# A change to a kernel

A Trainium2 kernel in raw Bass. Each change is traced through the code before it is run; then its result is given, and at the end why.

## The inputs

From the reference program:

~~~python
D_MODEL = 1024
BATCH = 1
SEQ = 256
DEPTH = 1
ML_HEADS = 4
ML_HEAD_DIM = 256
ML_W = ML_HEADS * ML_HEAD_DIM
ML_CHUNK = 64
SC_W = D_MODEL
CONV_K = 3
SB_HEADS = 16
SB_HEAD_DIM = 64
SB_W = SB_HEADS * SB_HEAD_DIM
SB_BLOCK = 128
N_BRANCH = 3
D_FF = 4 * D_MODEL
EPS = 1e-6
SPLIT_SIZES = (ML_W, ML_W, ML_W, ML_W, ML_HEADS, ML_HEADS,
               SC_W, SC_W, SC_W,
               SB_W, SB_W, SB_W,
               D_MODEL, D_MODEL, D_MODEL)
N_IN = sum(SPLIT_SIZES)
LRU_WIDTH = D_MODEL // 4
LRU_BLOCKS = 4
LRU_BLOCK_W = LRU_WIDTH // LRU_BLOCKS
LRU_CONV = 4
LRU_C = 8.0
GLA_HEADS = 4
GLA_DV = (D_MODEL // 4) // GLA_HEADS
GLA_DK = GLA_DV // 2
GLA_GATE_RANK = 16
GLA_TAU = 16.0
GLA_CHUNK = 64
MOBA_HEADS = 8
MOBA_DH = (D_MODEL // 2) // MOBA_HEADS
MOBA_BLOCK = 256
MOBA_TOPK = 3
MOBA_Q_CHUNK = 128
REL_BUCKETS = 32
REL_MAX_DIST = 128
D_FF_2 = -(-8 * D_MODEL // (3 * 256)) * 256
GLA_QK_W = GLA_HEADS * GLA_DK
GLA_V_W = GLA_HEADS * GLA_DV
RMS_EPS = 1e-6
def setup_inputs(seed=0):
    out = dict(first_inputs(seed))
    for name, value in second_inputs(seed + 1).items():
        if name != "x":
            out[name + "_2"] = value
    return out
def setup_inputs(seed=0):
    import zlib
    import numpy as np
    out = dict(_drawn_inputs(seed))
    spreads = {}
    factors = {'ml_norm_g': 4.042,
     'post_mix_norm_2': 3.472,
     'pre_ffn_norm_2': 3.398,
     'post_ffn_norm_2': 17.692,
     'lru_conv_b_2': 2.773,
     'lru_ba_2': 64.0,
     'lru_bx_2': 58.444,
     'gla_gate_b_2': 8.0,
     'gla_norm_2': 5.184,
     'rel_bias_2': 2.998}
    for name, (base, spread) in spreads.items():
        noise = np.random.default_rng([zlib.crc32(name.encode()), seed]).standard_normal(out[name].shape)
        drawn = base * np.exp(spread * noise) if base else spread * noise
        out[name] = __import__('jax').numpy.asarray(drawn.astype(out[name].dtype))
    for name, factor in factors.items():
        out[name] = (out[name] * factor).astype(out[name].dtype)
    return out
~~~

## The kernel

This version passes the check below. Parts that the changes do not touch are left out, as marked.

~~~python
from contextlib import ExitStack
import concourse.bass as bass
import concourse.mybir as mybir
F32 = mybir.dt.float32
F32R = mybir.dt.float32r
ALU = mybir.AluOpType
ACT = mybir.ActivationFunctionType
AX = mybir.AxisListType
P = 128
T = 256
TT = T // P
D = 1024
KD = D // P
NG = 512
UK = 4
EPS = 1e-6
MASKED = -1e30
ML_H, ML_D = 4, 256
# ... lines 19 to 28 left out
LRU_W, LRU_TAPS, LRU_C = 256, 4, 8.0
GLA_H, GLA_DK, GLA_DV, GLA_RANK, GLA_CHUNK, GLA_TAU = 4, 32, 64, 16, 64, 16.0
MB_H, MB_D = 8, 64
# ... lines 32 to 34 left out
C2_LRU = 0
# ... lines 36 to 42 left out
GELU_C = 2.0 * (2.0 / 3.141592653589793) ** 0.5
# ... lines 44 to 54 left out
def plan_groups():
# ... lines 56 to 73 left out
    halves("out", "w_out", 0, "xT", "tok")
    for j in range(D_FF // NG):
        g.append((f"up{j}", "w_up", [(j * NG, NG)], KD, "xT", "feat"))
# ... lines 77 to 84 stand in the diff
    g.append(("mqk1", w2, [(C2_MQ + 2 * P, 2 * P), (C2_MK + 2 * P, 2 * P)], KD, "xT", "feat"))
    halves("mix", "w_out_2", 0, "y2T", "tok")
# ... lines 87 to 90 left out
GROUPS = plan_groups()
G_AT = {grp[0]: n for n, grp in enumerate(GROUPS)}
UNITS = [(n, k, min(UK, grp[3] - k)) for n, grp in enumerate(GROUPS) for k in range(0, grp[3], UK)]
# ... lines 94 to 110 left out
def reads_before(n, eng):
    return sum(eng in readers(GROUPS[m][0]) for m in range(n + 1))
# ... lines 113 to 115 left out
TURN_AT = {}
_b = 0
for _name, _k, _ in TURNS:
    TURN_AT[_name] = _b
# ... lines 120 to 122 left out
U_IF = 1
# ... lines 124 to 130 stand in the diff
        return (stack or ctx).enter_context(nc.sbuf_tensor(name, shape, dt))
# ... lines 132 to 139 left out
    tok = sb("tok", [P, TT, D])
# ... lines 141 to 204 left out
    two = ExitStack()
    y2T_hi = sb("y2T_hi", [P, KD, T], F32R, stack=two)
    y2T_lo = sb("y2T_lo", [P, KD, T], F32R, stack=two)
    gain_b = sb("gain_b", [P, D], stack=two)
# ... lines 209 to 212 left out
    mixed = sb("mixed", [P, TT, D], stack=area)
    area.close()
    LC = LRU_W // P
# ... lines 216 to 223 stand in the diff
    mb_inv = sb("mb_inv", [P, MB_H, TT], stack=two)
    GD = GLA_H * GLA_DV
    gv = sb("gv", [P, TT, GD + GLA_RANK], stack=two)
    gqk = sb("gqk", [P, 2, T], stack=two)
# ... lines 228 to 231 left out
    gla = sb("gla", [P, 6, T], stack=two)
# ... lines 233 to 240 left out
    lruT = sb("lruT", [P, 2 * LC, T + LRU_TAPS - 1], stack=two)
# ... lines 242 to 245 left out
    M = [ctx.enter_context(nc.psum_tensor(f"m{i}", [P, NG], F32)) for i in range(4)]
    landed = [sem(f"landed{i}") for i in range(LANDS)]
    x_in, rows_in, con_in, small_in, gain_in, late_in = (
        sem(n) for n in ("x_in", "rows_in", "con_in", "small_in", "gain_in", "late_in"))
    tab_out, copies_out, bias_in, stored = (sem(n) for n in ("tab_out", "copies_out", "bias_in", "stored"))
    hi_ready, lo_ready, units_done = sem("hi_ready"), sem("lo_ready"), sem("units_done")
    read_act, read_dve = sem("read_act"), sem("read_dve")
    turned, turn_hi, turn_lo = sem("turned"), sem("turn_hi"), sem("turn_lo")
    sq_act, sq_dve, rstd_ready = sem("sq_act"), sem("sq_dve"), sem("rstd_ready")
    norm_act, norm_dve = sem("norm_act"), sem("norm_dve")
    act_step, dve_step, pool_step = sem("act_step"), sem("dve_step"), sem("pool_step")
# ... lines 257 to 271 left out
    mb_s, mb_logit, mb_max_ready, mb_e, mb_pt, mb_p, mb_av, mb_y = (
        sem(n) for n in ("mb_s", "mb_logit", "mb_max_ready", "mb_e", "mb_pt", "mb_p", "mb_av", "mb_y"))
    g_sets, glr_turned, glr_ready, g_gate, g_ln, g_min, g_cum, g_exp, g_qk, g_at, g_atc, g_atm = (
        sem(n) for n in ("g_sets", "glr_turned", "glr_ready", "g_gate", "g_ln", "g_min", "g_cum", "g_exp",
                         "g_qk", "g_at", "g_atc", "g_atm"))
    kl_turned, kl_ready, g_kv, g_state, g_o, g_osq, g_oss, g_rs, g_y, g_sig = (
        sem(n) for n in ("kl_turned", "kl_ready", "g_kv", "g_state", "g_o", "g_osq", "g_oss", "g_rs", "g_y",
                         "g_sig"))
    l_conv, l_gates, l_sig, l_exp, l_m2, l_mult, l_y, l_hi, l_lo, l_gin, l_gel, l_lam, l_sp, l_spn = (
# ... lines 281 to 290 left out
    def _(sp):
# ... lines 292 to 296 left out
        def load(u):
            n, k, m = UNITS[u]
            _, weight, segs, *_ = GROUPS[n]
            if u >= LANDS:
                sp.wait_ge(lo_ready, u - LANDS + 1)
            at = 0
# ... lines 303 to 308 left out
        for u in range(NU):
            load(u)
            if u == 0:
                sp.dma_start(w_if[:], dram["w_in"][:, C_IF:C_IF + 2 * ML_H].rearrange(
                    "(k p) n -> p k n", p=P)).then_inc(small_in, 16)
                sp.dma_start(b_if[:], dram["b_if"].to_broadcast([P, 2 * ML_H])).then_inc(small_in, 16)
                sp.dma_start(hot[:], dram["hot"]).then_inc(small_in, 16)
                sp.dma_start(sel[:], dram["sel"]).then_inc(small_in, 16)
                sp.dma_start(rel33[0:BUCKETS, :], dram["rel_bias_2"]).then_inc(small_in, 16)
            if u == 2:
                sp.wait_ge(tab_ready, 1)
                sp.dma_start(by_distance.rearrange("a (h j) -> (a h) j", h=MB_H), tab[:]).then_inc(tab_out, 16)
            if u == SB0:
                sp.wait_ge(tab_out, 16)
                sp.dma_start(by_query, by_distance.to_broadcast([P, MB_H * 2 * T])).then_inc(copies_out, 16)
            if u == FIRST_U["up1"]:
                sp.wait_ge(turn_lo, TURN_AT["merged"] + 4)
                sp.wait_ge(turn_hi, TURN_AT["merged"] + 4)
                sp.dma_start(gain_a[:], dram["norm_final_g"].to_broadcast([P, D])).then_inc(gain_in, 16)
            if u == B2 + 1:
                sp.wait_ge(x_done, 1)
                sp.dma_start(gw2[:], dram["gla_gate_w2_2"]).then_inc(late_in, 16)
                for i, name in enumerate(("lru_wa_2", "lru_wx_2")):
# ... lines 332 to 338 stand in the diff
                sp.dma_start(bias[:, :, 0:P], bass.AP(by_query.tensor, T - 1, [[row, P], [2 * T, MB_H], [1, P]])
                             ).then_inc(bias_in, 16)
                sp.dma_start(bias[:, :, P:3 * P],
                             bass.AP(by_query.tensor, T - 1 - P, [[row, P], [2 * T, MB_H], [1, T]])
# ... lines 343 to 354 stand in the diff
        def lhs_of(act):
            return {"xT": (xT_hi, xT_lo), "ysbT": (ysbT_hi, ysbT_lo), "ymlT": (ymlT_hi, ymlT_lo),
                    "yscT": (yscT_hi, yscT_lo), "aT": (aT_hi, aT_lo), "y2T": (y2T_hi, y2T_lo),
                    "a2T": (a2T_hi, a2T_lo)}[act]
        def turned_ready(stage, tiles):
            pe.wait_ge(turn_hi, TURN_AT[stage] + (tiles + 1) // 2)
            pe.wait_ge(turn_lo, TURN_AT[stage] + (tiles + 1) // 2)
        def wait_operand(name, act, k1):
# ... lines 363 to 379 left out
            elif k1 <= 2 * LC:
                pe.wait_ge(l_hi, 1)
                pe.wait_ge(l_lo, 1)
# ... lines 383 to 389 stand in the diff
            w, s = width(n), u % PARTS
            if k0 == 0 and n >= 2:
                for eng, seen in (("act", read_act), ("dve", read_dve)):
                    if eng in readers(GROUPS[n - 2][0]):
                        pe.wait_ge(seen, reads_before(n - 2, eng))
            pe.wait_ge(hi_ready, u + 1)
# ... lines 396 to 403 stand in the diff
                    for t in range(TT):
                        to = acc[:, n % 2, t, 0:w]
                        ts = slice(t * P, (t + 1) * P)
                        mm(to, xh[:, k0 + k, ts], whi[:, s, k, 0:w], start=first, stop=False)
                        mm(to, xh[:, k0 + k, ts], wlo[:, s, k, 0:w], start=False, stop=False)
                        last = mm(to, xl[:, k0 + k, ts], whi[:, s, k, 0:w], start=False, stop=end)
                else:
                    for c in range(w // P):
                        to = acc[:, n % 2, c // 2, (c % 2) * T:(c % 2 + 1) * T]
                        cs = slice(c * P, (c + 1) * P)
                        mm(to, whi[:, s, k, cs], xh[:, k0 + k, :], start=first and c % 2 == 0, stop=False,
                           skip_group_check=True)
                        mm(to, whi[:, s, k, cs], xl[:, k0 + k, :], start=False, stop=False,
                           skip_group_check=True)
                        last = mm(to, wlo[:, s, k, cs], xh[:, k0 + k, :], start=False, stop=end,
                                  skip_group_check=True)
            last.then_inc(units_done, 1)
        def turn(stage, src, col0=0, bank=0):
            _, kk, _ = [s for s in TURNS if s[0] == stage][0]
            if TURN_AT[stage]:
                pe.wait_ge(turn_hi, TURN_AT[stage])
                pe.wait_ge(turn_lo, TURN_AT[stage])
            for b in range(kk // 2):
                for i in range(2):
                    for t in range(TT):
                        k = 2 * b + i
                        last = nc.tensor.transpose(M[bank + b][:, (i * TT + t) * P:(i * TT + t + 1) * P],
                                                   src[:, t, col0 + k * P:col0 + (k + 1) * P], ident)
                last.then_inc(turned, 1)
# ... lines 433 to 483 left out
        def if_cols():
            pe.wait_ge(scans_ready, 1)
            for i, row in enumerate((i_row, bm_row)):
                for t in range(TT):
                    at = (i * TT + t) * ML_H
# ... lines 489 to 491 left out
        def ml_scores(h):
            s, b = M[2 * (h % 2)], M[2 * (h % 2) + 1]
            if h < 2:
                pe.wait_ge(sb_a, SB_H)
                pe.wait_ge(sb_y, SB_H)
                pe.wait_ge(read_dve, reads_before(G_AT["mlv1"], "dve"))
# ... lines 498 to 505 left out
        def ml_values(h):
# ... lines 507 to 514 left out
            mm(b[:, T + 1:T + 2], w[:, P:T], ones, start=True, stop=False)
# ... lines 516 to 526 stand in the diff
            mm(s[:, 0:P], q[:, 0:P], k[:, 0:P], start=True, stop=True)
            mm(s[:, P:3 * P], q[:, P:T], k, start=True, stop=True).then_inc(mb_s, 1)
        def mb_turn(h):
            pe.wait_ge(mb_e, h + 1)
# ... lines 531 to 542 stand in the diff
            mm(o[:, MB_D:2 * MB_D], p[:, T:3 * P], mbv[:, 1, v], start=False, stop=True).then_inc(mb_av, 1)
        def gla_rank():
            pe.wait_ge(read_dve, reads_before(G_AT["gv"], "dve"))
            pe.wait_ge(turn_hi, TURN_AT["gla"])
            pe.wait_ge(turn_lo, TURN_AT["gla"])
            for t in range(TT):
                last = nc.tensor.transpose(M[0][0:GLA_RANK, t * P:(t + 1) * P], gv[:, t, GD:GD + GLA_RANK], ident)
            last.then_inc(glr_turned, 1)
        def gla_gate():
            pe.wait_ge(late_in, LATE)
            pe.wait_ge(glr_ready, 1)
# ... lines 554 to 559 stand in the diff
                    hs = slice(h * GLA_DK, (h + 1) * GLA_DK)
                    last = mm(M[h][:, ts], kd[hs, ts], qd[hs, ts], start=True, stop=True)
            last.then_inc(g_at, 1)
        def gla_keys():
            pe.wait_ge(g_atc, 1)
            for t in range(TT):
                last = nc.tensor.transpose(M[3][:, t * P:(t + 1) * P], kl[:, t * P:(t + 1) * P], ident)
# ... lines 567 to 573 stand in the diff
                          start=True, stop=True)
            last.then_inc(g_kv, 1)
        def gla_values():
# ... lines 577 to 588 left out
                              skip_group_check=True)
# ... lines 590 to 596 stand in the diff
                        bs = slice(64 * b, 64 * b + 64)
                        last = mm(M[2 * i + b][bs, c * T:(c + 1) * T], wab[bs, i, c, :], lw[bs, 0, c, :],
                                  start=True, stop=True)
            last.then_inc(l_gates, 1)
# ... lines 601 to 605 left out
        mm(M[1][0:MB_H, :], rel33[:, :], hot[:, :], start=True, stop=True).then_inc(tab_done, 1)
        pe.wait_ge(vecs_ready, 1)
# ... lines 608 to 622 stand in the diff
            if name == "out0" and first_k:
                pe.wait_ge(read_dve, reads_before(G_AT["psc1"], "dve"))
                turn("merged", tok)
            if name == "up0" and first_k:
                norm_turn("h2", 2)
            if name == "gv" and first_k:
# ... lines 629 to 635 stand in the diff
                if_rows()
# ... lines 637 to 650 left out
            if u == TURN_SB:
                pe.wait_ge(sb_y, SB_H)
                pe.wait_ge(ml_y, ML_H)
                turn("ysb", tok)
            if u == TURN_ML:
# ... lines 656 to 688 stand in the diff
        activate = nc.scalar.activation
        def link(ins):
            steps[0] += 1
            ins.then_inc(act_step, 1)
            act.wait_ge(act_step, steps[0])
        def split(u):
# ... lines 695 to 701 left out
            activate(whi[:, u % PARTS, 0:m, 0:w], land[:, u % LANDS, 0:m, 0:w], ACT.Copy).then_inc(hi_ready, 1)
        def square(j, src):
            activate(tok[:, 0, :], src[:, 0, :], ACT.Square, accum_out=squares[:, j, 0:1]).then_inc(sq_act, 1)
        def scale(j, src, count):
            act.wait_ge(rstd_ready, j + 1)
            activate(tok[:, 0, :], src[:, 0, :], ACT.Copy, scale=rstd[:, j, 0:1]).then_inc(norm_act, 1)
        def turn_split(stage, hi, k_to=0, bank=0):
            _, kk, gain = [s for s in TURNS if s[0] == stage][0]
            for b in range(kk // 2):
                act.wait_ge(turned, TURN_AT[stage] + b + 1)
                if gain is None:
                    last = activate(hi[:, k_to + 2 * b:k_to + 2 * b + 2, :],
                                    M[bank + b][:, :].rearrange("p (k t) -> p k t", k=2), ACT.Copy)
# ... lines 715 to 721 stand in the diff
            act.wait_ge(units_done, LAST_U[name] + 1)
# ... lines 723 to 741 left out
        def ml_squares(h):
# ... lines 743 to 746 left out
            last.then_inc(ml_ss, 1)
# ... lines 748 to 754 stand in the diff
        def mb_weights(h):
            act.wait_ge(mb_pt, h + 1)
            if h >= 2:
                act.wait_ge(mb_av, h - 1)
            activate(mbp[:, h % 2], M[2][:, 0:3 * P], ACT.Copy).then_inc(mb_p, 1)
        def gla_logs():
# ... lines 761 to 764 left out
            activate(gla[:, 0], gla[:, 0], ACT.Ln, bias=1.0).then_inc(g_ln, 1)
        def gla_exps():
            act.wait_ge(g_cum, 1)
            activate(gla[:, 3], gla[:, 1], ACT.Exp).then_inc(g_exp, 1)
            activate(gla[:, 4], gla[:, 1], ACT.Exp, scale=-1.0).then_inc(g_exp, 1)
            activate(gla[:, 5], gla[:, 2], ACT.Exp).then_inc(g_exp, 1)
# ... lines 771 to 780 left out
        def lru_log():
            lam = vecs[:, V_AT["lru_lambda_2"]:V_AT["lru_lambda_2"] + LC]
            link(activate(lamb[:, 0], lam, ACT.Abs))
            activate(lamb[:, 1], lamb[:, 0], ACT.Exp, scale=-1.0).then_inc(l_lam, 1)
        def lru_sigmoids():
            act.wait_ge(l_gates, 1)
            for i, (at, name) in enumerate(((1, "lru_ba_2"), (2, "lru_bx_2"))):
                for c in range(LC):
                    for b in range(2):
                        bs = slice(64 * b, 64 * b + 64)
                        last = activate(lw[bs, at, c, :], M[2 * i + b][bs, c * T:(c + 1) * T], ACT.Sigmoid,
# ... lines 792 to 798 stand in the diff
            for c in range(LC):
                activate(lw[:, 3, c, :], lw[:, 1, c, :], ACT.Exp, scale=lamb[:, 6, c:c + 1])
            for c in range(LC):
                last = activate(lw[:, 4, c, :], lw[:, 1, c, :], ACT.Tanh, scale=lamb[:, 7, c:c + 1])
            last.then_inc(l_exp, 1)
        def lru_root():
            act.wait_ge(l_m2, 1)
            activate(lw[:, 4], lw[:, 6], ACT.Sqrt).then_inc(l_mult, 1)
# ... lines 807 to 817 stand in the diff
        activate(w_if_hi[:], w_if[:], ACT.Copy).then_inc(if_hi, 1)
        scale(0, x_tok, 1)
        act.wait_ge(tab_done, 1)
        activate(tab[:, :], M[1][0:MB_H, :], ACT.Copy).then_inc(tab_ready, 1)
        split(0)
        act.wait_ge(vecs_ready, 1)
        turn_split("x", xT_hi)
        split(1)
        for u in range(NU):
# ... lines 827 to 832 stand in the diff
                link(activate(e_row[:, :], f_row[:, :], ACT.Abs))
                link(activate(e_row[:, :], e_row[:, :], ACT.Exp, scale=-1.0))
                activate(e_row[:, :], e_row[:, :], ACT.Ln, bias=1.0).then_inc(e_ready, 1)
            if u == U_IF + 6:
                act.wait_ge(cols_turned, 1)
                act.wait_ge(c_ready, 1)
                activate(floor_col[:].rearrange("p t h -> p (t h)"), M[2][:, TT * ML_H:2 * TT * ML_H], ACT.Exp,
                         scale=-1.0).then_inc(floor_ready, 1)
# ... lines 841 to 850 left out
            if ends and name[:3] == "mlo":
                j = int(name[3])
                product_done(name)
                activate(mlo[:, :, j * NG:(j + 1) * NG], acc[:, n % 2], ACT.Exp, scale=-1.0).then_inc(read_act, 1)
            if ends and name[:3] in ("gsb", "gml", "gsc"):
                product_done(name)
                if name != "gsb0":
                    act.wait_ge(read_dve, reads_before(n - 1, "dve"))
                activate(gate[:], acc[:, n % 2], ACT.Sigmoid).then_inc(read_act, 1)
# ... lines 860 to 863 left out
            if ends and name[:3] == "scb":
                j = int(name[3])
                act.wait_ge(read_dve, reads_before(n, "dve"))
                activate(yscT_hi[:, 4 * j:4 * j + 4, :], conv[:], ACT.Copy).then_inc(ysc_hi, 1)
            if ends and name == "psc1":
                turn_split("merged", xT_hi)
            if ends and name == "out1":
                act.wait_ge(read_dve, reads_before(n, "dve"))
# ... lines 872 to 882 left out
            if ends and name == "down1":
                act.wait_ge(read_dve, reads_before(n, "dve"))
                square(2, x_tok)
                act.wait_ge(x_done, 1)
# ... lines 887 to 919 stand in the diff
                act.wait_ge(x_done, 2)
                square(5, x_tok)
                scale(5, x_tok, 4)
                turn_split("h4", xT_hi)
            if ends and name[:2] == "gu":
                j = int(name[2:])
                product_done(name)
                activate(sig2[:, j % 2, :], acc[:, n % 2, 0, :], ACT.Sigmoid).then_inc(sig2_ready, 1)
                act.wait_ge(read_dve, reads_before(n, "dve"))
                activate(a2T_hi[:, 2 * j:2 * j + 2, :].rearrange("p a b -> p (a b)"), act2[:, j % 2, :],
                         ACT.Copy).then_inc(act2_hi, 1)
            if ends and name == "dn1":
                act.wait_ge(read_dve, reads_before(n, "dve"))
                square(6, mixed)
    @block.vector
    def _(dve):
        v = nc.vector
        steps = [0]
        def link(ins):
            steps[0] += 1
            ins.then_inc(dve_step, 1)
            dve.wait_ge(dve_step, steps[0])
# ... lines 942 to 953 left out
        def scale(j, src):
            dve.wait_ge(rstd_ready, j + 1)
            v.tensor_scalar(tok[:, 1, :], src[:, 1, :], rstd[:, j, 1:2], None, ALU.mult).then_inc(norm_dve, 1)
        def turn_split(stage, hi, lo, k_to=0, bank=0):
            _, kk, gain = [s for s in TURNS if s[0] == stage][0]
            for b in range(kk // 2):
                dve.wait_ge(turn_hi, TURN_AT[stage] + b + 1)
                ks = slice(k_to + 2 * b, k_to + 2 * b + 2)
                if gain is None:
                    last = v.tensor_tensor(lo[:, ks, :], M[bank + b][:, :].rearrange("p (k t) -> p k t", k=2),
                                           hi[:, ks, :].bitcast(F32), ALU.subtract)
# ... lines 965 to 971 stand in the diff
        def product_done(name):
            dve.wait_ge(units_done, LAST_U[name] + 1)
        def sb_softplus(h):
            dve.wait_ge(sb_log, h + 1)
            w = sbw[:, h % 2]
            v.scalar_tensor_tensor(out=w, in0=M[h % 2][:, 0:3 * P], scalar=0.0, in1=w, op0=ALU.max,
                                   op1=ALU.add).then_inc(sb_t, 1)
# ... lines 979 to 1001 left out
        def conv_taps(j):
            for tap in reversed(range(CONV_K)):
                for i in range(4):
# ... lines 1005 to 1009 left out
                    else:
                        last = v.scalar_tensor_tensor(out=conv[:, i, :], in0=z, scalar=w, in1=conv[:, i, :],
                                                      op0=ALU.mult, op1=ALU.add)
                link(last)
        def mb_logits(h):
# ... lines 1015 to 1023 stand in the diff
            v.tensor_scalar(mb_max[:, h, :], mb_max[:, h, :], -1.0, None, ALU.mult).then_inc(mb_max_ready, 1)
        def mb_result(h):
            dve.wait_ge(mb_av, h + 1)
# ... lines 1027 to 1033 stand in the diff
            v.tensor_copy(glrT[:, :], M[0][0:GLA_RANK, 0:T]).then_inc(glr_ready, 1)
        def gla_cumulative():
            b = vecs[:, V_AT["gla_gate_b_2"]:V_AT["gla_gate_b_2"] + 1]
            dve.wait_ge(g_ln, 1)
            link(v.tensor_scalar(gla[:, 1], M[1][:, 0:T], b, 0.0, ALU.add, ALU.min))
            link(v.tensor_tensor(gla[:, 1], gla[:, 1], gla[:, 0], ALU.subtract))
            link(v.tensor_scalar(gla[:, 2], gla[:, 1], 1.0 / GLA_TAU, None, ALU.mult))
            dve.wait_ge(g_sets, 1)
            link(v.tensor_tensor_scan(gla[:, 1], gnew, gla[:, 2], 0.0, ALU.mult, ALU.add))
            cum = gla[:, 1].rearrange("p (n c) -> p n c", c=GLA_CHUNK)
            last = cum[:, :, GLA_CHUNK - 1:GLA_CHUNK].to_broadcast([P, T // GLA_CHUNK, GLA_CHUNK])
            v.tensor_tensor(gla[:, 2].rearrange("p (n c) -> p n c", c=GLA_CHUNK), last, cum,
# ... lines 1046 to 1051 stand in the diff
            v.tensor_tensor(kl, gqk[:, 1, :], gla[:, 5], ALU.mult).then_inc(g_qk, 1)
        def gla_keys():
            dve.wait_ge(kl_turned, 1)
            v.tensor_copy(kl_tok[:].rearrange("p t c -> p (t c)"), M[3][:, 0:T]).then_inc(kl_ready, 1)
# ... lines 1056 to 1068 left out
        def gla_result():
# ... lines 1070 to 1072 left out
            v.tensor_reduce(gss[:, 0, :], gsq, AX.X, ALU.add).then_inc(g_oss, 1)
# ... lines 1074 to 1078 left out
        def lru_decay():
            dve.wait_ge(l_lam, 1)
            e, w, w2, s = lamb[:, 1], lamb[:, 2], lamb[:, 3], lamb[:, 4]
# ... lines 1082 to 1095 left out
        def lru_conv():
            dve.wait_ge(g_sets, 1)
            dve.wait_ge(read_dve, reads_before(G_AT["lru"], "dve"))
            for tap in reversed(range(LRU_TAPS)):
                for c in range(LC):
                    r = V_AT["lru_conv_w_2"] + tap * LC + c
                    w, x = vecs[:, r:r + 1], lruT[:, c, tap:tap + T]
                    if tap == LRU_TAPS - 1:
                        last = v.tensor_scalar(lw[:, 0, c, :], x, w, None, ALU.mult)
                    else:
                        last = v.scalar_tensor_tensor(out=lw[:, 0, c, :], in0=x, scalar=w, in1=lw[:, 0, c, :],
                                                      op0=ALU.mult, op1=ALU.add)
                link(last)
            for c in range(LC):
                r = V_AT["lru_conv_b_2"] + c
# ... lines 1111 to 1119 stand in the diff
            link(v.tensor_scalar(q, p, 1.0, None, ALU.add))
            link(v.reciprocal(q, q))
            link(v.scalar_tensor_tensor(out=m2, in0=p, scalar=2.0, in1=q, op0=ALU.mult, op1=ALU.mult))
# ... lines 1123 to 1145 stand in the diff
                link(v.scalar_tensor_tensor(out=mixed[:, t, :], in0=mixed[:, t, :], scalar=rstd[:, j, t:t + 1],
                                            in1=gain[:, :], op0=ALU.mult, op1=ALU.mult))
# ... lines 1148 to 1162 left out
        for u in range(NU):
            n = UNITS[u][0]
# ... lines 1165 to 1170 stand in the diff
                v.tensor_tensor(if_tok[:], M[3][:, 0:TT * 2 * ML_H].rearrange("p (t c) -> p t c", t=TT),
                                b_if[:].unsqueeze(1).to_broadcast([P, TT, 2 * ML_H]), ALU.add).then_inc(if_ready, 1)
# ... lines 1173 to 1198 left out
            if ends and name[:3] in ("sbq", "sbk", "mlq", "mlk"):
# ... lines 1200 to 1203 left out
                v.tensor_scalar(to[:, 4 * j:4 * j + 4, :].rearrange("p a b -> p (a b)"), flat, by, None,
                                ALU.mult).then_inc(read_dve, 1)
# ... lines 1206 to 1250 left out
            if ends and name[:3] in ("psb", "pml", "psc"):
# ... lines 1252 to 1257 left out
                else:
                    link(v.tensor_tensor(gated[:], acc[:, n % 2], gate[:], ALU.mult))
                    v.tensor_tensor(m, m, gated[:], ALU.add).then_inc(read_dve, 1)
            if ends and name == "psc1":
                turn_split("merged", xT_hi, xT_lo)
            if ends and name[:3] == "out" or ends and name[:4] == "down":
# ... lines 1264 to 1266 left out
                v.tensor_tensor(x, acc[:, n % 2], x, ALU.add).then_inc(read_dve, 1)
            if ends and name == "out1":
                dve.wait_ge(read_dve, reads_before(n, "dve"))
# ... lines 1270 to 1272 left out
            if ends and name[:2] == "up":
                j = int(name[2:])
                dve.wait_ge(relu_ready, j + 1)
                v.scalar_tensor_tensor(out=relu2[:, j % 2, :], in0=flat, scalar=0.0, in1=relu[:, j % 2, :],
                                       op0=ALU.max, op1=ALU.mult).then_inc(read_dve, 1)
                dve.wait_ge(read_dve, reads_before(n, "dve"))
# ... lines 1279 to 1282 left out
            if ends and name == "down1":
                dve.wait_ge(read_dve, reads_before(n, "dve"))
                square(2, x_tok)
                dve.wait_ge(rstd_ready, 3)
                dve.wait_ge(gain_in, 16)
# ... lines 1288 to 1291 left out
                dve.wait_ge(x_done, 1)
# ... lines 1293 to 1321 stand in the diff
                    qk = mbqk[:, int(name[3])].rearrange("p c t -> p (c t)")
                    v.tensor_scalar(qk[:, 0:NG], acc[:, n % 2, 0, :], MB_D ** -0.5, None, ALU.mult)
# ... lines 1324 to 1326 left out
                elif name == "lru":
                    last = v.tensor_copy(lruT[:, :, LRU_TAPS - 1:], flat.rearrange("p (a b) -> p a b", b=T))
                else:
# ... lines 1330 to 1343 stand in the diff
                v.tensor_copy(mixed[:, :, j * NG:(j + 1) * NG], acc[:, n % 2]).then_inc(read_dve, 1)
# ... lines 1345 to 1351 stand in the diff
                scale(5, x_tok)
                turn_split("h4", xT_hi, xT_lo)
            if ends and name[:2] == "gu":
# ... lines 1355 to 1357 left out
                v.tensor_tensor(act2[:, j % 2, :], acc[:, n % 2, 1, :], sig2[:, j % 2, :],
                                ALU.mult).then_inc(read_dve, 1)
# ... lines 1360 to 1362 left out
                                ALU.subtract).then_inc(act2_lo, 1)
# ... lines 1364 to 1370 stand in the diff
        g = nc.gpsimd
        steps = [0]
        def link(ins):
            steps[0] += 1
            ins.then_inc(pool_step, 1)
            pool.wait_ge(pool_step, steps[0])
# ... lines 1377 to 1416 left out
        link(g.affine_select(out=gattn[:], in_=gattn[:], pattern=[[0, GLA_H], [0, TT], [1, P]],
                             compare_op=ALU.is_ge, fill=0.0, base=0, channel_multiplier=-1))
# ... lines 1419 to 1450 left out
def kernel(**inputs):
# ... lines 1452 to 1467 left out
    dram = {name: nc.dram_tensor("in_" + name, a.shape, F32, kind="ExternalInput").ap() for name, a in arrays.items()}
# ... lines 1469 to 1472 left out
~~~

## The check

Each version is built for the chip and then run in the instruction-level simulator with its race detector on. The run must end, and the outputs must be finite and agree with the reference within bounds. A version can fail by a data race, a semaphore race, a deadlock, NaN or inf, wrong values, a read of memory that it has not written, or a refusal by the build. The simulator fills memory that was never written with NaN and refuses most reads of bytes that still belong to an earlier tile.

## Change 1, to the kernel above

~~~diff
--- before.py
+++ after.py
@@ -77,8 +77,8 @@
     halves("down", "w_down", 0, "aT", "tok", KF)
     w2 = "w_in_2"
     g.append(("gv", w2, [(C2_GV, GLA_H * GLA_DV + GLA_RANK)], KD, "xT", "tok"))
+    g.append(("lru", w2, [(C2_LRU, 2 * LRU_W)], KD, "xT", "feat"))
     g.append(("gqk", w2, [(C2_GQ, 2 * P)], KD, "xT", "feat"))
-    g.append(("lru", w2, [(C2_LRU, 2 * LRU_W)], KD, "xT", "feat"))
     g.append(("gout", w2, [(C2_GOUT, GLA_H * GLA_DV)], KD, "xT", "tok"))
     g.append(("mqk0", w2, [(C2_MQ, 2 * P), (C2_MK, 2 * P)], KD, "xT", "feat"))
     g.append(("mv", w2, [(C2_MV, NG)], KD, "xT", "tok"))
@@ -124,7 +124,9 @@
 TURN_SB = ML0 + 6
 TURN_ML = TURN_SB + 2
 B2 = FIRST_U["gv"]
-MB0 = B2 + 12
+MB_AT = [(B2 + 11, 4), (B2 + 12, 2), (B2 + 12, 4), (B2 + 13, 2), (B2 + 14, 1), (B2 + 14, 3), (B2 + 15, 1),
+         (B2 + 15, 2), (B2 + 15, 4), (B2 + 16, 2), (B2 + 17, 1)]
+MB_TURN0, MB_TURN1 = (B2 + 15, 2), (B2 + 17, 2)
 def build(nc, dram, out):
     ctx = ExitStack()
     def sb(name, shape, dt=F32, stack=None):
@@ -216,8 +218,8 @@
     mbqk = sb("mbqk", [P, 2, 4, T], stack=two)
     mbv = sb("mbv", [P, TT, MB_H * MB_D], stack=two)
     bias = sb("bias", [P, MB_H, 3 * P], stack=two)
-    lw = sb("lw", [P, 10, LC, T], stack=two)
-    mbs = sb("mbs", [P, 2, 3 * P], stack=two)
+    lw = sb("lw", [P, 9, LC, T], stack=two)
+    mbs = sb("mbs", [P, 3, 3 * P], stack=two)
     mbp = sb("mbp", [P, 2, 3 * P], stack=two)
     mb_max = sb("mb_max", [P, MB_H, TT], stack=two)
     mb_sum = sb("mb_sum", [P, MB_H, TT], stack=two)
@@ -332,7 +334,8 @@
                     for c in range(LC):
                         sp.dma_start(wab[:, i, c, :], dram[name][2 * c:2 * c + 2].rearrange("b i j -> (b i) j")
                                      ).then_inc(late_in, 16)
-                sp.dma_start(gain_b[:], dram["post_mix_norm_2"].to_broadcast([P, D])).then_inc(late_in, 16)
+            if u == B2 + 5:
+                sp.dma_start(gain_b[:], dram["post_mix_norm_2"].to_broadcast([P, D])).then_inc(gain_in, 16)
             if u == B2 + 9:
                 sp.wait_ge(copies_out, 16)
                 row = MB_H * 2 * T - 1
@@ -343,12 +346,12 @@
                              ).then_inc(bias_in, 16)
             if u == FIRST_U["dn0"]:
                 sp.wait_ge(x_done, 2)
-                sp.dma_start(gain_b[:], dram["post_ffn_norm_2"].to_broadcast([P, D])).then_inc(late_in, 16)
+                sp.dma_start(gain_b[:], dram["post_ffn_norm_2"].to_broadcast([P, D])).then_inc(gain_in, 16)
         for t in range(TT):
             sp.wait_ge(x_done, 3 + t)
             sp.dma_start(out[t * P:(t + 1) * P, :], x_tok[:, t, :]).then_inc(stored, 16)
         sp.wait_ge(stored, 16 * TT)
-    LATE = 16 * (1 + 2 * LC + 1)
+    LATE = 16 * (1 + 2 * LC)
     @block.tensor
     def _(pe):
         mm = nc.tensor.matmul
@@ -383,7 +386,7 @@
                 turned_ready("gla", 2)
             else:
                 turned_ready("moba0" if k1 <= 6 else "moba1", 2)
-        def product(u, halfway):
+        def product(u, between):
             n, k0, m = UNITS[u]
             name, _, _, kk, act, form = GROUPS[n]
             xh, xl = lhs_of(act)
@@ -396,8 +399,8 @@
             pe.wait_ge(lo_ready, u + 1)
             for k in range(m):
                 first, end = k0 + k == 0, k0 + k == kk - 1
-                if k == m // 2:
-                    halfway(u)
+                if k > 0:
+                    between(u, k)
                 if k % 2 == 0:
                     wait_operand(name, act, k0 + k + 2)
                 if form == "tok":
@@ -516,11 +519,8 @@
             mm(b[:, T + 1:T + 2], w[:, T:T + P], ones, start=False, stop=True).then_inc(ml_num, 1)
         def mb_scores(h):
             pe.wait_ge(read_dve, reads_before(G_AT[f"mqk{h // 4}"], "dve"))
-            if h == 0:
-                pe.wait_ge(turn_hi, TURN_AT["gla"] + 1)
-                pe.wait_ge(turn_lo, TURN_AT["gla"] + 1)
             if h >= 2:
-                pe.wait_ge(mb_y, h - 1)
+                pe.wait_ge(mb_max_ready, h - 1)
             half, c, o = h // 4, h % 4 // 2, MB_D * (h % 2)
             q, k = mbqk[o:o + MB_D, half, c, :], mbqk[o:o + MB_D, half, 2 + c, :]
             s = M[h % 2]
@@ -531,12 +531,18 @@
             if h >= 1:
                 pe.wait_ge(mb_p, h)
             for i in range(3):
-                last = nc.tensor.transpose(M[2][:, i * P:(i + 1) * P], mbs[:, h % 2, i * P:(i + 1) * P],
+                last = nc.tensor.transpose(M[2][:, i * P:(i + 1) * P], mbs[:, h % 3, i * P:(i + 1) * P],
                                            ident)
             last.then_inc(mb_pt, 1)
         def mb_values(h):
             pe.wait_ge(mb_p, h + 1)
-            o, p = M[h % 2], mbp[:, h % 2]
+            if h == 0:
+                pe.wait_ge(read_dve, reads_before(G_AT["mv"], "dve"))
+                pe.wait_ge(turn_hi, TURN_AT["gla"] + 1)
+                pe.wait_ge(turn_lo, TURN_AT["gla"] + 1)
+            else:
+                pe.wait_ge(mb_y, h)
+            o, p = M[3], mbp[:, h % 2]
             v = slice(h * MB_D, (h + 1) * MB_D)
             mm(o[:, 0:MB_D], p[:, 0:P], mbv[:, 0, v], start=True, stop=True)
             mm(o[:, MB_D:2 * MB_D], p[:, P:T], mbv[:, 0, v], start=True, stop=False)
@@ -554,6 +560,7 @@
             mm(M[1][:, 0:T], gw2[:, :], glrT[:, :], start=True, stop=True).then_inc(g_gate, 1)
         def gla_scores():
             pe.wait_ge(g_qk, 3)
+            pe.wait_ge(l_sig, 1)
             for t in range(TT):
                 ts = slice(t * P, (t + 1) * P)
                 for h in range(GLA_H):
@@ -567,7 +574,6 @@
             last.then_inc(kl_turned, 1)
         def gla_additions():
             pe.wait_ge(kl_ready, 1)
-            pe.wait_ge(l_sig, 1)
             for n in range(3):
                 o, t = GLA_CHUNK * (n % 2), n // 2
                 last = mm(M[n][:, 0:GD], kl_tok[o:o + GLA_CHUNK, t, :], gv[o:o + GLA_CHUNK, t, 0:GD],
@@ -590,7 +596,7 @@
             last.then_inc(g_o, 1)
         def lru_gates():
             pe.wait_ge(l_conv, 1)
-            pe.wait_ge(kl_ready, 1)
+            pe.wait_ge(g_cum, 1)
             for i in range(2):
                 for c in range(LC):
                     for b in range(2):
@@ -608,15 +614,25 @@
         pe.wait_ge(tab_ready, 1)
         norm_turn("x", 1)
         def moba_step(i):
+            if 3 <= i < MB_H + 3:
+                mb_values(i - 3)
             if 2 <= i < MB_H + 2:
-                mb_values(i - 2)
-            if 1 <= i <= MB_H:
-                mb_turn(i - 1)
+                mb_turn(i - 2)
             if 0 <= i < MB_H:
                 mb_scores(i)
-        def halfway(u):
-            if MB0 <= u < MB0 + MB_H // 2:
-                moba_step(2 * (u - MB0))
+        def between(u, k):
+            if (u, k) == (B2 + 2, 2):
+                gla_rank()
+            if (u, k) == (B2 + 8, 2):
+                gla_keys()
+            if (u, k) in MB_AT:
+                moba_step(MB_AT.index((u, k)))
+            if (u, k) == MB_TURN0:
+                pe.wait_ge(mb_y, 4)
+                turn("moba0", tok, 2 * P, 0)
+            if (u, k) == MB_TURN1:
+                pe.wait_ge(mb_y, MB_H)
+                turn("moba1", tok, 4 * P, 1)
         for u in range(NU):
             name = GROUPS[UNITS[u][0]][0]
             first_k = UNITS[u][1] == 0
@@ -629,7 +645,7 @@
                 norm_turn("h3", 3)
             if name == "gu0" and first_k:
                 norm_turn("h4", 4)
-            product(u, halfway)
+            product(u, between)
             if u == U_IF:
                 if_gates()
             if u == U_IF + 2:
@@ -656,33 +672,19 @@
                 pe.wait_ge(yml_ready, 1)
                 turn("yml", mlo)
             if u == B2 + 2:
-                gla_rank()
-            if u == B2 + 3:
                 gla_gate()
             if u == B2 + 5:
+                lru_gates()
+            if u == B2 + 7:
                 gla_scores()
-            if u == B2 + 6:
-                gla_keys()
-            if u == B2 + 7:
-                lru_gates()
             if u == B2 + 8:
                 gla_additions()
             if u == B2 + 9:
                 gla_values()
             if u == B2 + 11:
                 pe.wait_ge(g_y, 1)
-                turn("gla", tok)
-            if MB0 <= u < MB0 + MB_H // 2:
-                moba_step(2 * (u - MB0) + 1)
-            if u == MB0 + 3:
-                pe.wait_ge(mb_y, 4)
-                turn("moba0", tok, 2 * P, 3)
-            if u == MB0 + 4:
-                moba_step(MB_H)
-            if u == MB0 + 5:
-                moba_step(MB_H + 1)
-                pe.wait_ge(mb_y, MB_H)
-                turn("moba1", tok, 4 * P, 3)
+                turn("gla", tok, 0, 3)
+            between(u, UNITS[u][2])
     @block.scalar
     def _(act):
         steps = [0]
@@ -715,7 +717,7 @@
                 else:
                     for i in range(2):
                         g = V_AT[gain] + 2 * b + i
-                        last = activate(hi[:, k_to + 2 * b + i, :], M[b][:, i * T:(i + 1) * T], ACT.Copy,
+                        last = activate(hi[:, k_to + 2 * b + i, :], M[bank + b][:, i * T:(i + 1) * T], ACT.Copy,
                                         scale=vecs[:, g:g + 1])
                 last.then_inc(turn_hi, 1)
         def product_done(name):
@@ -748,7 +750,7 @@
             act.wait_ge(ml_ss, h + 1)
         def mb_exps(h):
             act.wait_ge(mb_max_ready, h + 1)
-            s = mbs[:, h % 2]
+            s = mbs[:, h % 3]
             activate(s[:, 0:P], s[:, 0:P], ACT.Exp, bias=mb_max[:, h, 0:1], accum_out=mb_sum[:, h, 0:1])
             activate(s[:, P:3 * P], s[:, P:3 * P], ACT.Exp, bias=mb_max[:, h, 1:2],
                      accum_out=mb_sum[:, h, 1:2]).then_inc(mb_e, 1)
@@ -792,7 +794,7 @@
                                         bias=vecs[bs, V_AT[name] + c:V_AT[name] + c + 1])
             last.then_inc(l_sig, 1)
             act.wait_ge(l_gin, 1)
-            activate(lw[:, 9], lw[:, 8], ACT.Sigmoid, scale=GELU_C).then_inc(l_gel, 1)
+            activate(lw[:, 8], lw[:, 6], ACT.Sigmoid, scale=GELU_C).then_inc(l_gel, 1)
         def lru_decays():
             act.wait_ge(l_spn, 1)
             act.wait_ge(l_sig, 1)
@@ -807,11 +809,14 @@
         def lru_result():
             act.wait_ge(l_y, 1)
             activate(y2T_hi[:, 0:LC, :], lw[:, 7], ACT.Copy).then_inc(l_hi, 1)
-        def moba_step(i):
-            if 1 <= i <= MB_H:
-                mb_weights(i - 1)
-            if 0 <= i < MB_H:
-                mb_exps(i)
+        def moba_steps(of):
+            for at in of:
+                if at in MB_AT:
+                    i = MB_AT.index(at)
+                    if 2 <= i < MB_H + 2:
+                        mb_weights(i - 2)
+                    if 0 <= i < MB_H:
+                        mb_exps(i)
         act.wait_ge(x_in, 32)
         square(0, x_tok)
         act.wait_ge(small_in, 80)
@@ -827,6 +832,11 @@
             n = UNITS[u][0]
             name = GROUPS[n][0]
             ends = u == LAST_U[name]
+            if u == B2 + 12:
+                turn_split("gla", y2T_hi, LC, 3)
+            moba_steps([(u - 1, UNITS[u - 1][2])])
+            if u == MB_TURN1[0] + 1:
+                turn_split("moba1", y2T_hi, LC + 4, 1)
             split(u + 2)
             if u == U_IF + 2:
                 act.wait_ge(rows_ready, 1)
@@ -887,33 +897,28 @@
                 square(3, x_tok)
                 scale(3, x_tok, 3)
                 turn_split("h3", xT_hi)
+            if u == B2 + 1:
                 lru_log()
-            if u == B2 + 4:
+            if u == B2 + 3:
                 gla_logs()
                 gla_exps()
             if u == B2 + 6:
+                lru_sigmoids()
+            if u == B2 + 7:
+                lru_decays()
+            if u == B2 + 8:
                 gla_copies()
-            if u == B2 + 8:
-                lru_sigmoids()
                 act.wait_ge(read_dve, reads_before(G_AT["gout"], "dve"))
                 activate(gsig[:], gout[:], ACT.Sigmoid).then_inc(g_sig, 1)
             if u == B2 + 9:
-                lru_decays()
+                lru_root()
             if u == B2 + 10:
                 gla_squares()
-            if u == B2 + 11:
-                lru_root()
-            if u == MB0:
+            if u == B2 + 12:
                 lru_result()
-                turn_split("gla", y2T_hi, LC)
-            if MB0 <= u < MB0 + MB_H // 2:
-                moba_step(2 * (u - MB0))
-                moba_step(2 * (u - MB0) + 1)
-            if u == MB0 + 4:
-                turn_split("moba0", y2T_hi, LC + 2, 3)
-                moba_step(MB_H)
-            if u == MB0 + 5:
-                turn_split("moba1", y2T_hi, LC + 4, 3)
+            moba_steps([(u, k) for k in range(1, UNITS[u][2])])
+            if u == MB_TURN0[0]:
+                turn_split("moba0", y2T_hi, LC + 2, 0)
             if ends and name == "mix1":
                 act.wait_ge(read_dve, reads_before(n, "dve"))
                 square(4, mixed)
@@ -965,7 +970,7 @@
                 else:
                     for i in range(2):
                         g, k = V_AT[gain] + 2 * b + i, k_to + 2 * b + i
-                        last = v.scalar_tensor_tensor(out=lo[:, k, :], in0=M[b][:, i * T:(i + 1) * T],
+                        last = v.scalar_tensor_tensor(out=lo[:, k, :], in0=M[bank + b][:, i * T:(i + 1) * T],
                                                       scalar=vecs[:, g:g + 1], in1=hi[:, k, :].bitcast(F32),
                                                       op0=ALU.mult, op1=ALU.subtract)
                 last.then_inc(turn_lo, 1)
@@ -1015,9 +1020,9 @@
             dve.wait_ge(mb_s, h + 1)
             if h == 0:
                 dve.wait_ge(bias_in, 32)
-            if h >= 2:
-                dve.wait_ge(mb_pt, h - 1)
-            s = mbs[:, h % 2]
+            if h >= 3:
+                dve.wait_ge(mb_pt, h - 2)
+            s = mbs[:, h % 3]
             link(v.tensor_tensor(s, M[h % 2][:, 0:3 * P], bias[:, h, :], ALU.add))
             v.tensor_reduce(mb_max[:, h, 0:1], s[:, 0:P], AX.X, ALU.max)
             link(v.tensor_reduce(mb_max[:, h, 1:2], s[:, P:3 * P], AX.X, ALU.max))
@@ -1027,7 +1032,7 @@
             link(v.reciprocal(mb_inv[:, h, :], mb_sum[:, h, :]))
             for t in range(TT):
                 last = v.tensor_scalar(tok[:, t, 2 * P + h * MB_D:2 * P + (h + 1) * MB_D],
-                                       M[h % 2][:, t * MB_D:(t + 1) * MB_D], mb_inv[:, h, t:t + 1], None, ALU.mult)
+                                       M[3][:, t * MB_D:(t + 1) * MB_D], mb_inv[:, h, t:t + 1], None, ALU.mult)
             last.then_inc(mb_y, 1)
         def gla_rank():
             dve.wait_ge(glr_turned, 1)
@@ -1046,6 +1051,7 @@
                             ALU.subtract).then_inc(g_cum, 1)
         def gla_scaled():
             dve.wait_ge(g_exp, 4)
+            dve.wait_ge(read_dve, reads_before(G_AT["gqk"], "dve"))
             v.scalar_tensor_tensor(out=qd, in0=gqk[:, 0, :], scalar=float(GLA_DK) ** -0.5, in1=gla[:, 3],
                                    op0=ALU.mult, op1=ALU.mult).then_inc(g_qk, 1)
             v.tensor_tensor(kd, gqk[:, 1, :], gla[:, 4], ALU.mult).then_inc(g_qk, 1)
@@ -1111,9 +1117,9 @@
                 last = v.tensor_scalar(lw[:, 0, c, :], lw[:, 0, c, :], vecs[:, r:r + 1], None, ALU.add)
             last.then_inc(l_conv, 1)
             g = lruT[:, LC:2 * LC, LRU_TAPS - 1:]
-            link(v.tensor_tensor(lw[:, 8], g, g, ALU.mult))
-            link(v.tensor_scalar(lw[:, 8], lw[:, 8], 0.044715, 1.0, ALU.mult, ALU.add))
-            v.tensor_tensor(lw[:, 8], lw[:, 8], g, ALU.mult).then_inc(l_gin, 1)
+            link(v.tensor_tensor(lw[:, 6], g, g, ALU.mult))
+            link(v.tensor_scalar(lw[:, 6], lw[:, 6], 0.044715, 1.0, ALU.mult, ALU.add))
+            v.tensor_tensor(lw[:, 6], lw[:, 6], g, ALU.mult).then_inc(l_gin, 1)
         def lru_scan():
             dve.wait_ge(l_exp, 1)
             p, q, m2 = lw[:, 4], lw[:, 5], lw[:, 6]
@@ -1123,23 +1129,26 @@
             v.tensor_scalar(m2, m2, ROOT_FLOOR, None, ALU.max).then_inc(l_m2, 1)
         def lru_result():
             link(v.tensor_tensor(lw[:, 7], lw[:, 2], lw[:, 0], ALU.mult))
-            link(v.tensor_tensor(lw[:, 9], lw[:, 9], lruT[:, LC:2 * LC, LRU_TAPS - 1:], ALU.mult))
+            link(v.tensor_tensor(lw[:, 8], lw[:, 8], lruT[:, LC:2 * LC, LRU_TAPS - 1:], ALU.mult))
             dve.wait_ge(l_mult, 1)
             link(v.memset(lw[:, 4, :, 0:1], 1.0))
             link(v.tensor_tensor(lw[:, 5], lw[:, 7], lw[:, 4], ALU.mult))
             for c in range(LC):
                 last = v.tensor_tensor_scan(lw[:, 6, c, :], lw[:, 3, c, :], lw[:, 5, c, :], 0.0, ALU.mult, ALU.add)
             link(last)
-            v.tensor_tensor(lw[:, 7], lw[:, 6], lw[:, 9], ALU.mult).then_inc(l_y, 1)
+            v.tensor_tensor(lw[:, 7], lw[:, 6], lw[:, 8], ALU.mult).then_inc(l_y, 1)
         def lru_rest():
             dve.wait_ge(l_hi, 1)
             v.tensor_tensor(y2T_lo[:, 0:LC, :], lw[:, 7], y2T_hi[:, 0:LC, :].bitcast(F32),
                             ALU.subtract).then_inc(l_lo, 1)
-        def moba_step(i):
-            if 2 <= i < MB_H + 2:
-                mb_result(i - 2)
-            if 0 <= i < MB_H:
-                mb_logits(i)
+        def moba_steps(of):
+            for at in of:
+                if at in MB_AT:
+                    i = MB_AT.index(at)
+                    if 3 <= i < MB_H + 3:
+                        mb_result(i - 3)
+                    if 0 <= i < MB_H:
+                        mb_logits(i)
         def residual(j, gain, done):
             dve.wait_ge(rstd_ready, j + 1)
             for t in range(TT):
@@ -1165,6 +1174,11 @@
             name = GROUPS[n][0]
             ends = u == LAST_U[name]
             flat = acc[:, n % 2].rearrange("p a b -> p (a b)")
+            if u == B2 + 12:
+                turn_split("gla", y2T_hi, y2T_lo, LC, 3)
+            moba_steps([(u - 1, UNITS[u - 1][2])])
+            if u == MB_TURN1[0] + 1:
+                turn_split("moba1", y2T_hi, y2T_lo, LC + 4, 1)
             split(u + 2)
             if u == U_IF:
                 dve.wait_ge(if_done, 1)
@@ -1293,29 +1307,29 @@
                 square(3, x_tok)
                 scale(3, x_tok)
                 turn_split("h3", xT_hi, xT_lo)
+            if u == B2 + 2:
+                gla_rank()
                 lru_decay()
             if u == B2 + 3:
-                gla_rank()
+                gla_cumulative()
             if u == B2 + 4:
-                gla_cumulative()
-            if u == B2 + 5:
+                lru_conv()
+            if u == B2 + 6:
                 gla_scaled()
-            if u == B2 + 6:
-                lru_conv()
-            if u == B2 + 7:
+            if u == B2 + 8:
                 gla_keys()
+                lru_scan()
             if u == B2 + 9:
                 gla_states()
             if u == B2 + 10:
-                lru_scan()
                 gla_result()
             if u == B2 + 11:
                 lru_result()
-            if u == MB0:
+            if u == B2 + 12:
                 lru_rest()
-                turn_split("gla", y2T_hi, y2T_lo, LC)
-            if MB0 <= u < MB0 + MB_H // 2:
-                moba_step(2 * (u - MB0))
+            moba_steps([(u, k) for k in range(1, UNITS[u][2])])
+            if u == MB_TURN0[0]:
+                turn_split("moba0", y2T_hi, y2T_lo, LC + 2, 0)
             if ends and name in ("mqk0", "mqk1", "gqk", "mv", "gv", "gout", "lru"):
                 product_done(name)
                 if name[:3] == "mqk":
@@ -1330,14 +1344,6 @@
                     to = {"mv": mbv, "gv": gv, "gout": gout}[name]
                     last = v.tensor_copy(to[:], acc[:, n % 2, :, 0:width(n)])
                 last.then_inc(read_dve, 1)
-            if MB0 <= u < MB0 + MB_H // 2:
-                moba_step(2 * (u - MB0) + 1)
-            if u == MB0 + 4:
-                turn_split("moba0", y2T_hi, y2T_lo, LC + 2, 3)
-                moba_step(MB_H)
-            if u == MB0 + 5:
-                moba_step(MB_H + 1)
-                turn_split("moba1", y2T_hi, y2T_lo, LC + 4, 3)
             if ends and name[:3] == "mix" or ends and name[:2] == "dn":
                 j = int(name[-1])
                 product_done(name)
@@ -1345,7 +1351,7 @@
             if ends and name == "mix1":
                 dve.wait_ge(read_dve, reads_before(n, "dve"))
                 square(4, mixed)
-                dve.wait_ge(late_in, LATE)
+                dve.wait_ge(gain_in, 32)
                 residual(4, gain_b, 1)
                 dve.wait_ge(x_done, 2)
                 square(5, x_tok)
@@ -1364,7 +1370,7 @@
             if ends and name == "dn1":
                 dve.wait_ge(read_dve, reads_before(n, "dve"))
                 square(6, mixed)
-                dve.wait_ge(late_in, LATE + 16)
+                dve.wait_ge(gain_in, 48)
                 residual(6, gain_b, 2)
     @block.gpsimd
     def _(pool):
~~~

### Trace

1. Hunks in order.
- Groups: `lru` moves ahead of `gqk`.
- Schedule: `MB0` becomes `MB_AT` (11 places), `MB_TURN0`, `MB_TURN1`.
- Buffers: `lw` goes from 10 to 9 slots and `mbs` from 2 to 3.
- SP: the `gain_b` loads count on `gain_in`, and `LATE` drops by 16.
- PE `product`: a hook `between(u, k)` runs before each k > 0.
- PE MoBA: scores stay in M[0]/M[1] and now wait on `mb_max_ready`; values move to M[3]; the turn reads `mbs[h % 3]`.
- PE GLA/LRU: waits on `l_sig` and `g_cum` move.
- PE turns: gla goes to bank 3, moba0 to bank 0, moba1 to bank 1.
- ACT and DVE: `M[bank + b]`, new step order, `lw` 8 and 9 renumbered to 6 and 8.
- DVE: `gain_in` 32 and 48.

2. Group order. Each KD = 8 group is two units: gv +0/+1, lru +2/+3, gqk +4/+5, gout +6/+7, mqk0 +8/+9, mv +10/+11, mqk1 +12/+13 from B2. The passing code turns moba1 after unit B2+17. The printed `UNITS` alone would put mix0's second unit at B2+15, before its operand. Lines 94 to 110 are left out and may re-cut the mix units; units of two k-tiles at B2+16 onward would fit both the old turns and the new `(B2 + 16, 2)` and `(B2 + 17, 2)`. No finding rests on this, since the old placements had the same bounds.

3. LRU moved forward. DVE copies `lru` in iteration B2+3 and runs `lru_conv` in B2+4. PE `lru_gates` follows product B2+5 and writes M[0] to M[3]. Could M[1], the gate product, still be unread? `pe.wait_ge(g_cum, 1)` comes after the DVE read of M[1], and M[0] was read by the earlier `glr_ready` copy. `gla_scores` then writes all four banks after `pe.wait_ge(l_sig, 1)`, which follows the sigmoid reads. Both close.

4. GLA. `gla_scaled` in DVE iteration B2+6 waits for the gqk copy, made in iteration B2+5, so the wait is met. `gla_keys` at (B2+8, 2) waits `g_atc`, supplied by ACT's iteration B2+8 after `g_at` from the end of unit B2+7. `kl_ready` comes from DVE's iteration B2+8. No cycle appears.

5. `lw` slots. `lw[:, 6]` holds the gelu input; ACT reads it in `lru_sigmoids` into `lw[:, 8]`. Can `lru_scan` overwrite slot 6 early? It begins with `dve.wait_ge(l_exp, 1)`, an increment on a later ACT instruction in `lru_decays`, and the Trainium skill's PSUM page calls the ScalarE queue strict FIFO. Slots 0 to 8 fit nine.

6. Gain counts. `late_in` now totals 16 for `gw2` plus 4 × 16 for `wab`, equal to `LATE` = 80. `gain_in` reaches 16, 32, 48. The second load follows `sp.wait_ge(x_done, 1)`, after DVE passed `gain_in` 16; the third follows `x_done` 2, after 32. No wait can be met by a wrong increment.

7. `mbs` ring. Logits for h = 3 wait `mb_pt` ≥ 1, the transpose of head 0, which read slot 0. For h = 7 the wait is `mb_pt` ≥ 5, head 4, and both heads use slot 1. Closed. `mbp[h % 2]` is guarded by `mb_av` ≥ h - 1.

8. Score banks within the ring. Scores h = 2 write M[0] after `mb_max_ready` ≥ 1, after logits 0 read M[0]. Scores 6 wait for ≥ 5, which covers head 4. Values use M[3] behind `mb_y` ≥ h; head 0 waits for the gla split of M[3]. Closed for the ring alone.

9. The moba1 turn into M[1]. It waits `mb_y` ≥ 8, which lies behind all results and hence all logits, including head 7 in M[1]. Closed.

10. The moba0 turn into M[0]. `MB_AT` index 6 is (B2+15, 1) and index 7 is (B2+15, 2), the place of `MB_TURN0`. PE order:
- Step 6: values 3, turn 4, `mb_scores(6)`, which writes `M[6 % 2]` = M[0], `mb_s` = 7.
- The products of k = 1.
- Step 7: values 4, turn 5, scores 7 into M[1].
- `pe.wait_ge(mb_y, 4)`, then `turn("moba0", tok, 2 * P, 0)`, four transposes into M[0], columns 0 to 511.

Has DVE read the head 6 scores in M[0], columns 0 to 383, by then? The reader is `v.tensor_tensor(s, M[h % 2][:, 0:3 * P], bias[:, h, :], ALU.add)` with h = 6, and its completion shows in `mb_max_ready` = 7.

11. Every PE wait between `mb_scores(6)` and the transposes:
- values 4: `mb_p` ≥ 5 and `mb_y` ≥ 4. ACT step 6 runs `mb_weights(4)` before `mb_exps(6)`, so `mb_p` = 5 needs nothing of head 6. DVE step 6 runs `mb_result(3)`, giving `mb_y` = 4, before `mb_logits(6)`.
- turn 5: `mb_e` ≥ 6 (heads 0 to 5) and `mb_p` ≥ 5.
- scores 7: `mb_max_ready` ≥ 6 (heads 0 to 5) and the mqk1 copy.
- the turn: `turn_hi`/`turn_lo` for earlier stages, and `mb_y` ≥ 4.

None reaches 7 on `mb_max_ready` or 5 on `mb_y`. The waits of `product` on `hi_ready`, `lo_ready` and `read_dve` are taken at unit start, before step 6; `wait_operand` for k = 2 comes after `between`.

12. So nothing orders the DVE read of M[0] for head 6 against the PE transposes into that bank. The two engines can also meet in one bank × quadrant, which the Trainium skill's PSUM page calls a collision and says the chip does not arbitrate. Before the change the moba0 turn used bank 3, apart from the score banks.

13. Weighing. The space change removes one LC × T slot (2 KiB) and adds 3P floats (1.5 KiB), so it shrinks. The GLA, LRU and gain moves carry their waits. The remaining fault is the moba0 turn over unread head 6 scores, missing an ordering on any schedule. A race detector should report it before any value comparison, even if timing happened to favour DVE. The forecast is a data race on M[0].

Verdict before the run: it fails with a data race (chance of passing: 6 in 100).

### Result

The version failed with a data race.

~~~text
PsumBankConflict: PSUM bank conflict (core 0): PE WRITE(m0) and the earlier DVE READ(m0) both use PSUM bank 4, partitions 0-31, and nothing orders them: the earlier instruction is DVE instruction #447 and engine PE is only synchronized with DVE instructions through #446.
Prior Instruction I-9328 : DVE TensorTensor wait:S[mb_pt]>=4 out=[dt.float32@mbs_set:[[1152, 128], [1, 384]]] in=[dt.float32@m0_set:[[512, 128], [1, 384]], dt.float32@bias_set+2304:[[3072, 128], [1, 384]]] op=AluOpType.add  update:S[dve_step]++1
Current Instruction I-5733 :  PE Matmult wait:S[turn_lo]>=25 out=[dt.float32@m0_set:[[512, 128], [1, 128]]] in=[dt.float32@con_set:[[384, 128], [1, 128]], dt.float32@tok_set+256:[[2048, 128], [1, 128]]] start_tensor_calc=True stop_tensor_calc=True is_transpose=True tile_size=(128, 128) tile_position=(0, 0) 
~~~

## Trying a fix

Steps 10 to 12 found this fault. `I-9328`, DVE #447, waits `mb_pt` >= 4, so h = 6: it reads `M[0]`. `I-5733` is the moba0 transpose into m0 at `turn_lo` >= 25; PE knows DVE only through #446. The turn needs `mb_max_ready` >= 7.

~~~diff
--- before.py
+++ after.py
@@ -630,4 +630,5 @@
             if (u, k) == MB_TURN0:
                 pe.wait_ge(mb_y, 4)
+                pe.wait_ge(mb_max_ready, MB_H - 1)
                 turn("moba0", tok, 2 * P, 0)
             if (u, k) == MB_TURN1:
~~~

The seventh `mb_max_ready` follows, through `link`, the DVE read of the head 6 scores, so the transposes into `M[0]` come after it. It needs only `mb_s` = 7 and `mb_pt` >= 4, both supplied by PE before the turn, so no cycle forms. The moba1 turn already waits for `mb_y` = 8. What remains is a fault in the later MoBA steps or the mix units, whose cutting is left out, that this race hid; that risk is moderate. Chance of passing: 85 in 100.

The patched version passed the check.

The run confirms that the added wait cures the race and that no later fault in the simulated run was hidden; the patched version was not run on a chip. The wait also puts the turn after DVE's maxima and negation for head 6, which the race does not require. Raising the turn's `mb_y` count to 5 would also serve, since `mb_result(4)` follows `mb_logits(6)` on DVE. "It needs only `mb_s` = 7 and `mb_pt` >= 4" is too narrow: DVE first runs `mb_result(3)`, which waits for `mb_av` >= 4.

## Why change 1 failed

The Trainium skill's PSUM page gives the deciding rule: PE and VectorE may not access one bank and quadrant at once, and the chip does not arbitrate. Before the change the moba0 turn used bank 3, away from the score banks. On a chip the missing order could raise a collision or let DVE read overwritten scores (not run).

The trace in hindsight. The cause was reached before the run. Steps 10 and 11 decided it, and both hold: head 6 scores in M[0], and no PE wait reaching 7 on `mb_max_ready` or 5 on `mb_y`. Recounted, `MB_AT` indices 6 and 7, the `mbs` slots, `LATE` = 80, and the 2 KiB and 1.5 KiB hold. Step 1 is wrong that a wait on `g_cum` moves: in `lru_gates` that wait is new and replaces the one on `kl_ready`; only the wait on `l_sig` moves. Step 2 guessed the unit sizes past B2+15 from left-out lines, and step 4 relied on the unprinted body of `gla_copies`; the verdict needed neither. The patched version keeps the moved GLA, LRU and gain lines, so its pass supports the closings in steps 3 to 9 in the simulator only.

To carry over. When a write, such as a turn, is moved into a PSUM bank that a pipelined ring still uses, take the last ring entry written there before it and check that a wait, directly or through another engine, reaches a count published after the read of that entry. A count from a result step that the reader runs before that read does not cover it.
